# A change to a kernel

A Trainium2 kernel in raw Bass. Each change is traced through the code before it is run; then its result is given, and at the end why.

## The inputs

From the reference program:

~~~python
D_MODEL = 1024
BATCH = 1
SEQ = 256
DEPTH = 1
DEC_BATCH = 8
DEC_SEQ = 1
PAST_LEN = 2048
PAGE_SIZE = 128
A_HEADS = 8
HEAD_DIM = 64
A_WIDTH = A_HEADS * HEAD_DIM
PATTERNS = ((128, 1), (512, 4), (2048, 16))
MAX_WINDOW = 2048
BLOCK = 128
NUM_BUCKETS = 32
MAX_DISTANCE = 2048
SCALE = HEAD_DIM ** -0.5
NEG = -1e30
R_HEADS = 8
R_HEAD = 64
R_WIDTH = R_HEADS * R_HEAD
DECAY_LORA = 64
AAA_LORA = 64
GATE_LORA = 128
GN_EPS = 64e-5
N_RWKV_COLS = 3 * R_WIDTH + DECAY_LORA + AAA_LORA + GATE_LORA
N_IN_COLS = 3 * A_WIDTH + N_RWKV_COLS + 2 * D_MODEL
N_EXPERTS = 32
TOP_K = 4
D_EXPERT = D_MODEL
SWIGLU_LIMIT = 7.0
SWIGLU_ALPHA = 1.702
MOE_BLOCK = 128
RMS_EPS = 1e-6
kernel_name = 'dilated_rwkv7_moe_hybrid_step'
_drawn_inputs = setup_inputs
def setup_inputs(seed: int = 0) -> dict:
    key = jax.random.key(seed)
    ks = iter(jax.random.split(key, 40))
    nrm = lambda shape, scale: jax.random.normal(next(ks), shape, jnp.float32) * scale
    wbuf = min(MAX_WINDOW, PAST_LEN)
    L = DEPTH
    return {
        'x_prompt': nrm((BATCH, SEQ, D_MODEL), 1.0),
        'x_sample': nrm((DEC_BATCH, DEC_SEQ, D_MODEL), 1.0),
        'cache_k': nrm((L, DEC_BATCH, wbuf, A_HEADS, HEAD_DIM), 1.0),
        'cache_v': nrm((L, DEC_BATCH, wbuf, A_HEADS, HEAD_DIM), 1.0),
        'state_wkv': nrm((L, DEC_BATCH, R_HEADS, R_HEAD, R_HEAD), 0.3),
        'state_shift': nrm((L, DEC_BATCH, N_RWKV_COLS), 1.0),
        'rel_bias': nrm((NUM_BUCKETS, A_HEADS), 0.3),
        'ln1': 1.0 + nrm((L, D_MODEL), 0.01),
        'w_in': nrm((L, D_MODEL, N_IN_COLS), D_MODEL ** -0.5),
        'rwkv_mu': jax.random.uniform(next(ks), (L, N_RWKV_COLS), jnp.float32),
        'w0': jax.random.uniform(next(ks), (L, R_WIDTH), jnp.float32, -4.0, 1.0),
        'w_decay_up': nrm((L, DECAY_LORA, R_WIDTH), 0.5 * DECAY_LORA ** -0.5),
        'a0': nrm((L, R_WIDTH), 0.1),
        'w_a_up': nrm((L, AAA_LORA, R_WIDTH), AAA_LORA ** -0.5),
        'w_g_up': nrm((L, GATE_LORA, R_WIDTH), GATE_LORA ** -0.5),
        'k_k': 0.85 + nrm((L, R_WIDTH), 0.05),
        'k_a': 1.0 + nrm((L, R_WIDTH), 0.05),
        'r_k': nrm((L, R_HEADS, R_HEAD), 0.1),
        'gn_w': 1.0 + nrm((L, R_WIDTH), 0.01),
        'gn_b': nrm((L, R_WIDTH), 0.01),
        'w_branch_a': nrm((L, A_WIDTH, D_MODEL), A_WIDTH ** -0.5),
        'w_branch_b': nrm((L, R_WIDTH, D_MODEL), R_WIDTH ** -0.5),
        'w_out': nrm((L, D_MODEL, D_MODEL), D_MODEL ** -0.5),
        'ln2': 1.0 + nrm((L, D_MODEL), 0.01),
        'w_router': nrm((L, D_MODEL, N_EXPERTS), D_MODEL ** -0.5),
        'b_router': nrm((L, N_EXPERTS), 0.01),
        'w_gate_up': nrm((L, N_EXPERTS, D_MODEL, 2 * D_EXPERT), D_MODEL ** -0.5),
        'b_gate_up': nrm((L, N_EXPERTS, 2 * D_EXPERT), 0.01),
        'w_down': nrm((L, N_EXPERTS, D_EXPERT, D_MODEL), D_EXPERT ** -0.5),
        'b_down': nrm((L, N_EXPERTS, D_MODEL), 0.01),
        'ln_f': 1.0 + nrm((D_MODEL,), 0.01),
    }
def setup_inputs(seed=0):
    import zlib
    import numpy as np
    out = dict(_drawn_inputs(seed))
    spreads = {}
    factors = {'ln1': 2.77,
     'gn_w': 21.521,
     'gn_b': 36.812,
     'b_gate_up': 23.156,
     'b_down': 64.0,
     'ln_f': 166.049,
     'ln2': 4.089,
     'b_router': 4.273}
    for name, (base, spread) in spreads.items():
        noise = np.random.default_rng([zlib.crc32(name.encode()), seed]).standard_normal(out[name].shape)
        drawn = base * np.exp(spread * noise) if base else spread * noise
        out[name] = __import__('jax').numpy.asarray(drawn.astype(out[name].dtype))
    for name, factor in factors.items():
        out[name] = (out[name] * factor).astype(out[name].dtype)
    return out
~~~

## The kernel

This version passes the check below. Parts that the changes do not touch are left out, as marked.

~~~python
import concourse.bass as bass
from concourse import mybir
from contextlib import ExitStack
import numpy as np
F32 = mybir.dt.float32
I32 = mybir.dt.int32
ALU = mybir.AluOpType
ACT = mybir.ActivationFunctionType
AX = mybir.AxisListType
D = 1024
S = 256
NB = 8
T = S + NB
ROWS = [128, 128, NB]
NM = len(ROWS)
KD = D // 128
H = 8
# ... lines 18 to 22 left out
CH = 32
NCH = S // CH
NE = 32
FE = 1024
SLOT = 64
OWN = NB
FREE = SLOT - OWN
PASSES = -(-S // FREE)
# ... lines 31 to 39 left out
CONSTS = (("ident", 128), ("ones", 128), ("slots", 128), ("idstack", 64), ("quad", 72), ("head_sum", 128), ("head_mean", 128),
# ... lines 41 to 44 left out
def shape_constants():
# ... lines 46 to 64 left out
    def count(d):
# ... lines 66 to 78 left out
    pr = lambda first, last: [f"pr{n}" for n in range(first, last + 1)]
# ... lines 80 to 108 left out
def build(nc, A, O):
# ... lines 110 to 113 left out
    BG, BU, BY, BX = [bank[j] for j in ("lo1", "ro1", "rk", "ht10")]
    BA = ((bank["ro2"], bank["ro0"]), (bank["lo0"], bank["ht11"]))
    with ExitStack() as ctx:
        def sb(name, n, dt=F32, parts=128):
            return ctx.enter_context(nc.sbuf_tensor(name, [parts, n], dt))
        def sem(name):
            return ctx.enter_context(nc.semaphore(name))
        RING = sb("ring", 24576)
        WORK = sb("work", 28600)
        PS = [ctx.enter_context(nc.psum_tensor(f"ps{b}", [128, 512], F32)) for b in range(8)]
        def view(base, off, *dims):
            n = int(np.prod(dims))
            v = base[:, off:off + n]
            if len(dims) > 1:
                names = "abcd"[:len(dims)]
                v = v.rearrange("p (" + " ".join(names) + ") -> p " + " ".join(names),
                                **{k: d for k, d in zip(names[1:], dims[1:])})
            return v
        def bc(ap, at, n):
            ap = ap.unsqueeze(at)
            shape = list(ap.shape)
            shape[at] = n
            return ap.broadcast_to(shape)
        starts = [sum(w for _, w in CONSTS[:i]) for i in range(len(CONSTS))]
        C = {n: view(WORK, at, w) for (n, w), at in zip(CONSTS, starts)}
        C["before"] = view(WORK, 24320, 128)
# ... lines 140 to 160 left out
        rinv = small(H, 2)
# ... lines 162 to 193 left out
        ssb = view(WORK, 22792, 2, 384)
# ... lines 195 to 219 left out
        natC = view(RING, 20480 + 2048, 2, 512)
        natB = view(RING, 20480 + 3072, 2, 512)
        aA, aAT, aL1T, aL2T, aAuk, aBrk, aBrb, aA2, aA2T, aI, aIm = arr
        AV = aL1T
        HG = view(RING, 1024 * 10, 2, 2, 4, 128)
# ... lines 225 to 231 stand in the diff
        YT = view(WORK, 20744 + 6176, 4, T)
        e4w = view(WORK, 20744 + 4096, 4, T)
        dtmp = view(WORK, 20744 + 1024, NCH, 4, 64)
        UNIT = [view(RING, 4096 * 5, 4096), view(RING, 4096 * 2, 4096), view(RING, 4096 * 3, 4096), view(WORK, KEPT, 4096),
                view(WORK, 13256, 4096), view(RING, 4096 * 4, 4096), view(WORK, 24504, 4096), view(RING, 0, 4096),
                view(RING, 4096, 4096), view(WORK, 4616, 4096)]
        acc = view(WORK, 4616, NM, D)
        gsamp = view(WORK, 8712, PASSES * NE)
        accs = view(WORK, 8872, 512)
# ... lines 241 to 246 left out
        eps2, sq2, rs2, lss2, most, thr, marks = [kept(n) for n in (1, 3, 3, 1, 1, PASSES, PASSES)]
# ... lines 248 to 263 left out
        sel = place(2, 2, SLOT)
        selgT = place(256)
        pick = place(SLOT)
        gsT = place(NB)
# ... lines 268 to 273 left out
        posx = place(2, PASSES * NE + 2)
        gate = place(NM, NE)
# ... lines 276 to 284 left out
        actT = place(4, 128)
        yS = place(512)
        selg = place(2, 128)
        lgT = sg[:, 0:264]
        place = places(12232, 13256)
        selgT_e = [place(256), selgT]
# ... lines 291 to 296 stand in the diff
        SEM = {}
        def S_(name):
            if name not in SEM:
                SEM[name] = sem(name)
            return SEM[name]
# ... lines 302 to 306 left out
        def psum(job, *dims, parts=128):
            return view(PS[bank[job]], 0, *dims)[:parts]
# ... lines 309 to 318 left out
            def ready(self, ins, name, n=1):
                ins.then_inc(S_(name), 1)
                self.eng.wait_ge(S_(name), n)
# ... lines 322 to 327 left out
        def _(sp):
            def load(dst, src, name):
                sp.dma_start(dst, src).then_inc(S_(name), 16)
            def wait_pe(job):
                sp.wait_ge(full[bank[job]], turn[job])
            for m in range(2):
                load(X[:, m, :], A["x_prompt"][0, m * 128:(m + 1) * 128, :], f"ld_x{m}")
            load(X[:NB, 2, :], A["x_sample"][:, 0, :], "ld_x2")
            load(C["ident"], A["c_mats"][:, 0:128], "ld_ident")
            row = lambda name, n: A[name].rearrange("l (c p) -> (l c) p", p=128)
            load(par[P_LN1:P_LN1 + 8, :], row("ln1", 8), "ld_ident")
            def load_win(i, part=""):
                c0, n = {"": (0, 768), "a": (0, 384), "b": (384, 384), "but last": (0, 640)}[part]
                src = A["w_in"][0, :, GROUPS[i] * 768 + c0:GROUPS[i] * 768 + c0 + n].rearrange("(k p) n -> p k n", p=128)
                load(WIN[i % 2][:, :, c0:c0 + n], src, f"ld_win0{part}" if part in ("a", "b") else f"ld_win_{i % 2}")
            load_win(0, "a")
            for name, at, n in (("rwkv_mu", P_MU, CR), ("w0", P_W0, 4), ("a0", P_A0, 4),
                                ("k_k", P_KK, 4), ("k_a", P_KA, 4), ("gn_w", P_GW, 4), ("gn_b", P_GB, 4)):
                load(par[at:at + n, :], row(name, n), "ld_par")
            load(par[P_RK:P_RK + 4, :], A["r_k"][0].rearrange("(c a) d -> c (a d)", a=2), "ld_par")
            load(ss[:NB * CR, :], A["state_shift"][0].rearrange("b (c p) -> (b c) p", p=128), "ld_ss")
            load_win(0, "b")
            load(WORK[:, 128:EARLY], A["c_mats"][:, 128:EARLY], "ld_mats")
            load_win(1)
            load(wlora[0:64, 0, :], A["w_decay_up"][0], "ld_lora")
            load(wlora[64:128, 0, :], A["w_a_up"][0], "ld_lora")
            load(wlora[:, 1, :], A["w_g_up"][0], "ld_lora")
            load(relb[:32, :], A["rel_bias"], "ld_bias")
            load(hot_p[:32], A["c_hot_p"], "ld_bias")
            load(log_p[:H], A["c_log_p"], "ld_bias")
            load(hot_s[:32], A["c_hot_s"], "ld_bias")
            load(log_s[:64], A["c_log_s"], "ld_bias")
            cuts = ((0, 128, 1920, 1), (1, 96, 1536, 4), (2, 96, 0, 16))
            def load_cached(dst, src, b, name):
                for t, n, first, step in cuts:
                    rows = src[0, b, first:first + step * (n - 1) + 1:step].rearrange("s h d -> s (h d)")
                    load(dst[:n, t, :], rows, name)
            def load_new(dst, new, b, name):
                load(dst[96:97, 2, :], new[b:b + 1, 2, :], name)
            def load_v(v):
                load_cached(Kb[v % 4], A["cache_v"], v, f"ld_v{v // 4}")
                load_new(Kb[v % 4], vn, v, f"ld_v{v // 4}")
            def load_k(b):
                load_cached(Kb[b % 4], A["cache_k"], b, f"ld_k{b % 4}")
            def load_q(i):
                load(qB[i], qn_d[2 * i:2 * i + 2].unsqueeze(0).broadcast_to([128, 2, 512]), f"ld_qB{i}")
            sp.wait_ge(S_("pool_early"), 1)
# ... lines 375 to 378 left out
            sp.wait_ge(S_("st_qn"), 16)
# ... lines 380 to 382 left out
            after(sp, "kn2")
# ... lines 384 to 391 left out
            load(own, A["c_own"], "ld_own")
            for m in range(2):
                sp.dma_start(O["pk"][0, 0, m * 128:(m + 1) * 128].rearrange("s h d -> s (h d)"), kn[:, m, :]).then_inc(S_("st_out"), 16)
            sp.dma_start(O["sk"][0, :, 0].rearrange("b h d -> b (h d)"), kn[:NB, 2, :]).then_inc(S_("st_out"), 16)
            for b in range(4, NB):
                sp.wait_ge(S_("s_red"), b - 3)
                load_k(b)
                load_new(Kb[b % 4], kn, b, f"ld_k{b % 4}")
            after(sp, "vn2")
            for m in range(2):
                sp.dma_start(O["pv"][0, 0, m * 128:(m + 1) * 128].rearrange("s h d -> s (h d)"), vn[:, m, :]).then_inc(S_("st_out"), 16)
            sp.dma_start(O["sv"][0, :, 0].rearrange("b h d -> b (h d)"), vn[:NB, 2, :]).then_inc(S_("st_out"), 16)
            wait_pe("pr17")
            load_win(4)
            for v in range(4):
                sp.wait_ge(S_("s_red"), v + 5)
# ... lines 408 to 413 left out
            after(sp, "sv")
            load(wa, A["w_branch_a"][0].rearrange("(k p) n -> p k n", p=128), "ld_wa")
            load(wb, A["w_branch_b"][0].rearrange("(k p) n -> p k n", p=128), "ld_wb")
# ... lines 417 to 419 left out
            load(last_win, A["w_in"][0, :, 41 * 128:42 * 128].rearrange("(k p) n -> p k n", p=128), "ld_win_1")
            wait_pe("s7")
            sp.wait_ge(S_("st_sv"), 16)
            for vh in range(2):
                for b in range(NB):
                    p0 = vh * 64 + b * H
                    load(svec[p0:p0 + H], sv_d[b].rearrange("x (h d) -> h x d", h=H), "ld_svec")
            after(sp, "st7")
            load(wo, A["w_out"][0].rearrange("(k p) n -> p k n", p=128), "ld_wo")
            sp.wait_ge(S_("ld_ysn"), 16)
            wgu = A["w_gate_up"][0]
            wdn = A["w_down"][0]
            def load_pairs(count, first, used, least=1):
# ... lines 433 to 438 stand in the diff
                            src = wgu[bass.ds(first + j, 1), u * 256:(u + 1) * 256, :].rearrange("a (p j) n -> p (a j n)", j=2)
                        else:
                            j, u = 2 * i + (x - 8) // 2, x % 2
                            src = wdn[bass.ds(first + j, 1), u * 512:(u + 1) * 512, :].rearrange("a (p j) n -> p (a j n)", j=4)
                        sp.dma_start(UNIT[n % HOMES], src).then_inc(S_(f"ld_u{n % HOMES}"), 16)
            with sp.Fori(0, 3) as t:
                load_pairs(5, sp.snap(t * 10), sp.snap(t * 60))
            load_pairs(1, 30, 180)
            sp.wait_ge(S_("npass"), 1)
            passes = sp.value_load(npass[0:1, 0:1], min_val=1, max_val=PASSES)
            with sp.If(passes > 1):
                with sp.Fori(1, passes) as p:
                    with sp.Fori(0, 3) as t:
                        load_pairs(5, sp.snap(t * 10), sp.snap(p * (6 * NE) + t * 60), HOMES)
                    load_pairs(1, 30, sp.snap(p * (6 * NE) + 180))
            sp.wait_ge(S_("unit_used"), sp.snap(passes * (6 * NE) + (HOMES + 183 - 6 * NE)))
            load(lnfb, A["ln_f"].unsqueeze(0).broadcast_to([128, D]), "ld_lnf")
            for m in range(2):
                for g in range(2):
                    sp.wait_ge(S_("y"), 2 * m + g + 1)
                    sp.dma_start(O["yp"][0, m * 128:(m + 1) * 128, g * 512:(g + 1) * 512], acc[:, m, g * 512:(g + 1) * 512]).then_inc(S_("st_y"), 16)
            sp.wait_ge(S_("st_y"), 16 * 4)
        @block.scalar
        def _(act):
            A_ = Chain(act, "act_step")
            def evacuate(job, dst, src, func=ACT.Copy, **kw):
                take(act, job)
                A_.free(nc.scalar.activation(dst, src, func, **kw), job)
            act.wait_ge(S_("eps"), 1)
            A_(nc.scalar.activation(rs1[:1, 0:1], eps[:1], ACT.Sqrt))
            for m in range(NM):
                n = ROWS[m]
                act.wait_ge(S_(f"ld_x{m}"), 16)
                A_(nc.scalar.activation(XS[:n, m, :], X[:n, m, :], ACT.Square, accum_out=sq1[:n, m:m + 1]))
                A_.ready(nc.scalar.activation(rs1[:n, m:m + 1], sq1[:n, m:m + 1], ACT.Sqrt, bias=eps[:n], scale=1.0 / D), "rms1", m + 1)
                if m == 0:
                    evacuate("ln1T", parT[:, P_LN1:P_LN1 + 8], psum("ln1T", 8))
            for m in range(NM):
# ... lines 477 to 479 left out
                for c in range(4):
                    ins = nc.scalar.activation(hT[:, 4 + c, m * 128:m * 128 + n], psum(job, 4, n)[:, c], ACT.Copy,
                                               scale=parT[:, P_LN1 + 4 + c:P_LN1 + 5 + c])
                    A_.free(ins, job) if c == 3 else A_(ins)
# ... lines 484 to 492 left out
            def natural(name, dst):
                for m in range(NM):
                    evacuate(f"{name}{m}", dst[:ROWS[m], m, :], psum(f"{name}{m}", 512, parts=ROWS[m]))
# ... lines 496 to 506 left out
            def exponents(h):
                act.wait_ge(S_("scores"), h + 1)
                for t, (c0, c1) in enumerate(((0, 128), (128, 384))):
                    v = ssb[:, h % 2, c0:c1]
                    ins = nc.scalar.activation(v, v, ACT.Exp, bias=negm[:, h, t:t + 1], accum_out=lsum[:, h, t:t + 1])
                    A_.ready(ins, "probs", 2 * h + t + 1)
# ... lines 513 to 541 left out
            for c in range(4):
# ... lines 543 to 546 left out
                dst = scanX[:, c * NCH:(c + 1) * NCH, CH:2 * CH]
# ... lines 548 to 553 left out
            act.wait_ge(S_("st_out"), 16 * 6)
# ... lines 555 to 564 left out
            A_.ready(nc.scalar.activation(r3(e[1]), prv, ACT.Exp, scale=-DECAY), "decays", 2)
            A_.ready(nc.scalar.activation(r3(e[2]), cur, ACT.Exp, scale=DECAY), "decays", 3)
            act.wait_ge(S_("rest_sum"), 1)
            A_.ready(nc.scalar.activation(e[3], e[3], ACT.Exp, scale=-DECAY), "decays", 4)
            A_.ready(nc.scalar.activation(svT[:, :, 0, :].rearrange("p b c -> p c b"), sgs, ACT.Exp, scale=-DECAY), "decays", 5)
# ... lines 570 to 573 left out
            for m in range(2):
                for k, dst in (("tV", natV), ("tK", natK), ("tC", natC), ("tB", natB)):
                    evacuate(f"{k}{m}", dst[:, m, :], psum(f"{k}{m}", 512))
# ... lines 577 to 580 left out
            for k, dst in (("A2T", aA2T), ("X1T", aA), ("X", aA2), ("XT", aA2T), ("LX", aAT), ("LX2", aA2), ("AV", AV)):
                for pr in range(2):
                    evacuate(f"{k}{pr}", dst[:, pr], psum(f"{k}{pr}", 2, 4, 64))
# ... lines 584 to 588 left out
            def chunk_inputs(m):
                for c in range(4 * m, 4 * m + 4):
                    if c == 0:
                        evacuate("TZ0", stc[0], psum("TZ0", 2, 4, 64)[:, 1])
                    else:
                        take(act, f"TZ{c}")
                        A_.ready(nc.scalar.activation(Zc[:, c], psum(f"TZ{c}", 2, 4, 64)[:, 1], ACT.Copy), "z_out", c)
            chunk_inputs(0)
            chunk_inputs(1)
            A_(nc.scalar.activation(lss[:1], eps[:1], ACT.Sqrt))
            evacuate("wkv", wkvn[:64], psum("wkv", 4, 128, parts=64))
            for c in range(4):
                after(act, f"mu{c}")
                A_.ready(nc.scalar.activation(e4w[:, c, :], YT[:, c, :], ACT.Square), "y_sq", c + 1)
            for c in range(4):
                evacuate(f"va{c}", e4w[:, c, :], psum(f"va{c}", T), ACT.Sqrt, bias=gn_eps)
            act.dma_start(O["pwkv"][0, 0].rearrange("(c a) v k -> v c a k", a=2),
                          wkvn[:64].rearrange("p c (a k) -> p c a k", a=2)).then_inc(S_("st_out"), 16)
            def rms2(i):
                m = MORDER[i]
                n = ROWS[m]
                if m == 1:
                    after(act, "wo10")
                    A_.ready(nc.scalar.activation(h2[:, m, 0:512], acc[:, m, 0:512], ACT.Square, accum_out=sqh[:, 0, 0:1]), "sq_first", 1)
                    after(act, "wo11")
                    A_(nc.scalar.activation(h2[:, m, 512:D], acc[:, m, 512:D], ACT.Square, accum_out=sq2[:, m:m + 1]))
                    act.wait_ge(S_("ms_first"), 1)
                    A_.ready(nc.scalar.activation(rs2[:, m:m + 1], sq2[:, m:m + 1], ACT.Sqrt, bias=sqh[:, 0, 1:2], scale=1.0 / D), "rms2", i + 1)
                    return
                after(act, "wo2" if m == 2 else "wo01")
                A_(nc.scalar.activation(h2[:n, m, :], acc[:n, m, :], ACT.Square, accum_out=sq2[:n, m:m + 1]))
                A_.ready(nc.scalar.activation(rs2[:n, m:m + 1], sq2[:n, m:m + 1], ACT.Sqrt, bias=eps2[:n], scale=1.0 / D), "rms2", i + 1)
# ... lines 621 to 623 left out
            act.wait_ge(S_("st_out"), 16 * 7)
# ... lines 625 to 627 left out
            for g in range(2):
                A_.ready(nc.scalar.activation(accs[g * 64:g * 64 + NB], acc[:NB, 2, g * 512:(g + 1) * 512], ACT.Copy), "samp_x", g + 1)
# ... lines 630 to 634 left out
            A_(nc.scalar.activation(lss2[:1], eps2[:1], ACT.Exp))
            h2_T(1)
            def route_exp(i):
# ... lines 638 to 640 left out
                A_.ready(nc.scalar.activation(rexp[:n, m, :], lgt[:n, m, 0:NE], ACT.Exp, bias=ngm[:n, m:m + 1]), "r_exp", i + 1)
# ... lines 642 to 645 left out
            for g in range(2):
                nc.scalar.activation(gsT[g * 64:g * 64 + NE], PS[BX][0:NE, 0:NB], ACT.Copy).then_inc(S_("gate_s_out"), 1)
            route_exp(2)
            def gathered(half, count, b):
                act.wait_ge(S_("xg_full"), count)
                nc.scalar.activation(XG[:, half, :, :, OWN:SLOT],
                                     PS[b][:, :].rearrange("p (c e s) -> p c e s", c=4, e=2)[:, :, :, OWN:SLOT], ACT.Copy)\
                  .then_inc(S_("xgT_out"), 1)
            for h_ in range(2):
                for e_ in range(2):
# ... lines 656 to 663 stand in the diff
            def sigmoid(it):
                act.wait_ge(S_("gt"), it + 1)
                nc.scalar.activation(sg, gt, ACT.Sigmoid, scale=ALPHA).then_inc(S_("sg"), 1)
            def act_transposed(it):
                act.wait_ge(S_("actT_full"), it + 1)
                nc.scalar.activation(actT, PS[BX][:, :].rearrange("p (c s) -> p c s", c=4), ACT.Copy).then_inc(S_("actT_out"), 1)
            def expert_rows(it, used):
                act.wait_ge(S_("samp_out"), it + 1)
                act.wait_ge(S_("unit_used"), used)
                nc.scalar.activation(yS, PS[BY][:, :], ACT.Copy).then_inc(S_("y_out"), 1)
            with act.Fori(0, passes) as p:
                with act.Fori(0, NE // 2) as pair:
                    pr = act.snap(p * (NE // 2) + pair)
                    gathered(1, pr * 2 + 2, BY)
                    sigmoid(pr * 2)
                    act.wait_ge(S_("selgT_full"), pr + 1)
                    nc.scalar.activation(selgT_e[0], PS[BY][:, 0:256], ACT.Copy)
                    nc.scalar.activation(selgT_e[1], PS[BY][:, 256:512], ACT.Copy).then_inc(S_("selgT_out"), 1)
                    act_transposed(pr * 2)
                    gathered(0, pr * 2 + 3, BX)
# ... lines 684 to 687 left out
            A_(nc.scalar.activation(lss2[:1], eps2[:1], ACT.Sqrt))
            for m in range(2):
                act.wait_ge(S_("cmb_full"), m + 1)
                for g in range(2):
                    A_.ready(nc.scalar.activation(h2[:, m, g * 512:(g + 1) * 512], PS[BA[m][g]][:, :], ACT.Square,
                                                  accum_out=sqh[:, m, 0:1] if g == 0 else sq2[:, m:m + 1]), "sq_half", 2 * m + g + 1)
                act.wait_ge(S_("sq_sum"), m + 1)
                A_.ready(nc.scalar.activation(rs2[:, m:m + 1], sq2[:, m:m + 1], ACT.Sqrt, bias=sqh[:, m, 1:2], scale=1.0 / D), "rms3", m + 1)
                if m == 0:
                    act.wait_ge(S_("samp_ms"), 1)
                    A_.ready(nc.scalar.activation(rss, PS[BX][:, 0:1], ACT.Sqrt, bias=eps2, scale=1.0 / D), "samp_rms", 1)
            for g in (1, 0):
                act.wait_ge(S_("y_samp"), 2 - g)
                if g:
                    act.wait_ge(S_("samp_rs"), 1)
                    A_(nc.scalar.activation(accs[64:64 + NB], accs[64:64 + NB], ACT.Copy, scale=rss[64:64 + NB]))
                act.dma_start(O["ys"][:, 0, g * 512:(g + 1) * 512], accs[g * 64:g * 64 + NB]).then_inc(S_("st_samp"), 16)
            act.wait_ge(S_("st_samp"), 32)
        @block.gpsimd
        def _(pool):
# ... lines 708 to 712 left out
            G_.ready(nc.gpsimd.tensor_copy(relb64[:32], bc(relb[:32], 1, NB)), "pool_early", 2)
            pool.wait_ge(S_("rows_out"), 1)
            pool.dma_start(bvec_d, bc(bvec[:H], 1, BROWS)).then_inc(S_("bias_rows"), 16)
# ... lines 716 to 721 left out
            for b in range(NB):
# ... lines 723 to 725 left out
                G_.ready(nc.gpsimd.tensor_tensor(Kb[b % 4], Kb[b % 4],
                                                 bc(qB[b // 2][:, b % 2, :], 1, 3), ALU.mult), "pool_prod", b + 1)
# ... lines 728 to 730 left out
            sw = A["state_wkv"][0].rearrange("b h v k -> (b h) v k")
            ow = O["swkv"][0].rearrange("b h v k -> (b h) v k")
            pool.wait_ge(full[bank["s7"]], turn["s7"])
            over_v = lambda t: bc(t, 1, 16)
            over_k = lambda t: bc(t, 2, E64)
            vw, vk, vb_, vkr, vv, vr_ = range(6)
            for q in range(2):
# ... lines 738 to 748 left out
                for vh in range(2):
                    ps_ = slice(vh * 64, vh * 64 + 64)
                    v0 = vh * 32 + q * 16
                    G_(tt(S1t[ps_], over_k(svec[ps_, vv, v0:v0 + 16]), over_v(svec[ps_, vkr]), ALU.mult))
                G_(tt(S1, S1, S1t, ALU.add))
# ... lines 754 to 758 left out
                pool.wait_ge(S_("st_S"), 32 * (q + 1))
            pool.dma_start(ys_d.rearrange("a r v -> (a r) v"), ysm.rearrange("p a b -> p (a b)")).then_inc(S_("st_S"), 16)
            pool.wait_ge(S_("st_S"), 32 * 2 + 16)
            pool.dma_start(ysn[:NB * 4].rearrange("r (h a v) -> r h a v", h=2, a=2),
                           ys_d.rearrange("a (r h) v -> r h a v", h=2)).then_inc(S_("ld_ysn"), 16)
# ... lines 764 to 773 stand in the diff
            load(wr.rearrange("p (u j) e -> p u j e", j=2), A["w_router"][0].rearrange("(u p j) e -> p u j e", p=128, j=2), "ld_router")
            load(brow_r, A["b_router"].broadcast_to([128, NE]), "ld_router")
# ... lines 776 to 785 stand in the diff
            rows = [slice(g * 64, g * 64 + NB) for g in range(2)]
            G_.ready(tt(accs[rows[1]], accs[rows[1]], lnfb[rows[1], 512:D], ALU.mult), "y_samp", 1)
            G_(tt(accs[rows[0]], accs[rows[0]], lnfb[rows[0], 0:512], ALU.mult))
            pool.wait_ge(S_("samp_rs"), 1)
            G_.ready(nc.gpsimd.tensor_scalar(accs[rows[0]], accs[rows[0]], rss[rows[0]], None, ALU.mult), "y_samp", 2)
        @block.vector
        def _(dve):
            V = Chain(dve, "dve_step")
            v = nc.vector
            def tt(out, a, b, op):
                return v.tensor_tensor(out, a, b, op)
            def parc(at, n=4, width=T):
                return bc(parT[:, at:at + n], 2, width)
# ... lines 799 to 812 left out
            V.free(tt(bvec[:H], psum("bvp", NREL, parts=H), log_p[:H], ALU.add), "bvp")
            take(dve, "bvs")
            V.free(tt(biasS[:64], psum("bvs", NKEY, parts=64), log_s[:64], ALU.add), "bvs")
            V.ready(v.memset(mcount, 0.0), "rows_out", 1)
            def score(h):
                take(dve, f"s{h}")
                if h >= 2:
                    take(dve, f"pt{h - 2}")
                w = ssb[:, h % 2, :]
                V.free(v.scalar_tensor_tensor(w, psum(f"s{h}", 384), SCALE, B3[:, h, :], ALU.mult, ALU.add), f"s{h}")
                V(v.tensor_reduce(negm[:, h, 0:1], w[:, 0:128], AX.X, ALU.max, negate=True))
                V.ready(v.tensor_reduce(negm[:, h, 1:2], w[:, 128:384], AX.X, ALU.max, negate=True), "scores", h + 1)
# ... lines 825 to 833 stand in the diff
                V.ready(v.tensor_reduce(scs[:, :, b * H:(b + 1) * H], src, AX.X, ALU.add),
                        "s_red", b + 1)
            def own_columns(g):
                if g == 0:
                    dve.wait_ge(S_("ld_own"), 16)
                take(dve, f"pv{g}")
                V.free(tt(pvm[:, g, :], psum(f"pv{g}", 512), own, ALU.mult), f"pv{g}")
            def bonus(c):
                take(dve, f"bo{c}")
                V.free(tt(bT[:, c, :], psum(f"bo{c}", T), vT[:, c, :], ALU.mult), f"bo{c}")
                V(v.tensor_scalar(bT[:, c, :], bT[:, c, :], parT[:, P_GB + c:P_GB + c + 1], None, ALU.add))
# ... lines 845 to 847 left out
            def shifted(first, last):
# ... lines 849 to 854 left out
                return tt(w, w, r, ALU.add)
# ... lines 856 to 872 left out
            V.free(v.scalar_tensor_tensor(s64[:64], psum("sst", NKEY, parts=64), SCALE, biasS[:64], ALU.mult, ALU.add), "sst")
# ... lines 874 to 896 left out
            src, dst = scanX, scanY
            for i, reach in enumerate((1, 2, 4, 8, 16)):
                ins = tt(dst[:, :, CH:2 * CH], src[:, :, CH:2 * CH], src[:, :, CH - reach:2 * CH - reach], ALU.add)
                V.ready(ins, "scan_done", 1) if i == 4 else V(ins)
                src, dst = dst, src
# ... lines 902 to 908 left out
            V(v.scalar_tensor_tensor(e4w, aT, -1.0, kT, ALU.add, ALU.mult))
# ... lines 910 to 914 left out
            V(tt(kT, kT, e4w, ALU.add))
# ... lines 916 to 1038 left out
            for c in range(4):
# ... lines 1040 to 1043 left out
                V(v.scalar_tensor_tensor(y, y, parT[:, P_GW + c:P_GW + c + 1], bT[:, c, :], ALU.mult, ALU.add))
# ... lines 1045 to 1047 left out
            for d in range(KD):
                merge("mb", 1, d)
                V.ready(tt(mixT[:, d, :], sgT[:, d, :], sgT[:, KD + d, :], ALU.add), "mix", d + 1)
            for t, value in ((eps2, 1e-6), (lgt, BIG), (posx, 0.0), (yS, 0.0), (thr, 1.0), (gsamp, 0.0), (accs, 0.0)):
                V(v.memset(t, value))
            for b in range(PASSES):
                V(v.memset(marks[:, b:b + 1], float(FREE * b) if b else -1.0))
            V.ready(v.memset(selgT, 0.0), "moe_zero", 1)
            chosen = C["quad"][:, 32:32 + NE + 1]
            V.ready(v.tensor_scalar(pick, C["ones"][:, 0:SLOT], chosen[:, 0:1], None, ALU.mult), "pick", 1)
            def residual(m, halves=(0, 1)):
# ... lines 1059 to 1061 left out
                if m == 2:
                    take(dve, "wo2")
                    for j in range(4):
                        ins = tt(a(j % 2), PS[bank["wo2"]][32 * j:32 * j + n, :], x(j % 2) if j < 2 else a(j % 2), ALU.add)
                        V.free(ins, "wo2") if j == 3 else V(ins)
                else:
                    for g in halves:
                        take(dve, f"wo{m}{g}")
                        V.free(tt(a(g), psum(f"wo{m}{g}", 512, parts=n), x(g), ALU.add), f"wo{m}{g}")
            def norm2(i):
# ... lines 1072 to 1075 left out
                if m == 1:
                    for g in range(2):
                        q = slice(g * 512, (g + 1) * 512)
# ... lines 1079 to 1082 left out
            def route(i):
# ... lines 1084 to 1086 left out
                V.free(tt(lgt[:n, m, 0:NE], psum(f"ro{m}", NE, parts=n), brow_r[:n], ALU.add), f"ro{m}")
# ... lines 1088 to 1091 left out
            dve.wait_ge(S_("ld_acc"), 48)
            residual(0, (0,))
            residual(2)
            dve.wait_ge(S_("ld_ln2"), 16)
# ... lines 1096 to 1100 left out
            V.ready(v.tensor_scalar(sqh[:, 0, 1:2], sqh[:, 0, 0:1], 1.0 / D, 1e-6, ALU.mult, ALU.add), "ms_first", 1)
            residual(1, (1,))
            def gates(i):
                m = MORDER[i]
                n = ROWS[m]
                dve.wait_ge(S_("r_exp"), i + 1)
                V(tt(gate[:n, m, :], rexp[:n, m, :], selr[:n, m, :], ALU.mult))
                V(v.tensor_reduce(gsum[:n, m:m + 1], gate[:n, m, :], AX.X, ALU.add))
                V(v.reciprocal(gsum[:n, m:m + 1], gsum[:n, m:m + 1]))
                V.ready(v.tensor_scalar(gate[:n, m, :], gate[:n, m, :], gsum[:n, m:m + 1], None, ALU.mult), "gate", i + 1)
            dve.wait_ge(S_("ld_router"), 48)
# ... lines 1112 to 1116 left out
            gates(0)
# ... lines 1118 to 1120 left out
            for q in (0, 64):
                V(v.tensor_copy(gsamp[q:q + NB, 0:NE], PS[BX][q:q + NB, 64:64 + NE]))
            take(dve, "rk")
            for m in range(2):
                V(v.scalar_tensor_tensor(posx[:, m, 0:NE], psum("rk", 3, NE)[:, m, :], 1.0, selr[:, m, :], ALU.add, ALU.mult))
            V.ready(tt(sel, bc(C["slots"].rearrange("p (e s) -> p e s", e=2), 1, 2), bc(posx[:, :, 0:2], 3, SLOT), ALU.is_equal), "sel", 1)
            V.free(v.tensor_reduce(most, psum("rk", 3, NE)[:, 2, :], AX.X, ALU.max), "rk")
# ... lines 1128 to 1139 stand in the diff
            def activate(it, used):
                dve.wait_ge(S_("unit_used"), used)
                v.tensor_scalar(gt, PS[BG][:, :], LIMIT, None, ALU.min).then_inc(S_("gt"), 1)
                v.tensor_scalar(up, PS[BU][:, :], LIMIT, -LIMIT, ALU.min, ALU.max).then_inc(S_("up"), 1)
                dve.wait_ge(S_("gt"), it + 1)
                dve.wait_ge(S_("up"), it + 1)
                v.scalar_tensor_tensor(up, up, 1.0, gt, ALU.add, ALU.mult).then_inc(S_("upgt"), 1)
# ... lines 1147 to 1149 left out
            def pick_bias(e_, ex):
                v.tensor_scalar(pick_e[e_], C["ones"][:, 0:SLOT], chosen[:, bass.ds(ex, 1)], None,
                                ALU.mult).then_inc(S_("pick"), 1)
            def sample_rows(it):
                dve.wait_ge(S_("y_out"), it + 2)
                dve.wait_ge(S_("samp_out"), it + 1)
                v.scalar_tensor_tensor(accs, yS, gsamp[:, bass.ds(it, 1)], accs, ALU.mult, ALU.add).then_inc(S_("samp_out"), 1)
            with dve.Fori(0, passes) as p:
                with dve.Fori(0, NE // 2) as pair:
# ... lines 1159 to 1162 left out
                    for n in range(4):
                        v.tensor_scalar(sel[:, n // 2, n % 2, :], C["slots"][:, 0:SLOT], posx[:, n // 2, bass.ds(it0 + 2 + n % 2, 1)], None,
                                        ALU.is_equal).then_inc(S_("sel_next"), 1)
                    pick_bias(1, ex0 + 1)
                    for e_ in range(2):
                        for m in range(2):
                            v.tensor_scalar(selg_e[e_][:, m, :], C["slots"], posx[:, m, bass.ds(it0 + e_, 1)],
                                            gate[:, m, bass.ds(ex0 + e_, 1)], ALU.is_equal, ALU.mult).then_inc(S_("selg"), 1)
# ... lines 1171 to 1176 left out
            last = dve.snap(passes * NE)
            dve.wait_ge(S_("samp_out"), last + 1)
            V(tt(gt, accs, accs, ALU.mult))
            V.ready(v.tensor_reduce(sqs, gt, AX.X, ALU.add), "samp_sq", 1)
            def sum_squares(m):
                dve.wait_ge(S_("sq_half"), 2 * m + 1)
                V.ready(v.tensor_scalar(sqh[:, m, 1:2], sqh[:, m, 0:1], 1.0 / D, 1e-6, ALU.mult, ALU.add), "sq_sum", m + 1)
            def norm3(m, g):
                a = acc[:, m, g * 512:(g + 1) * 512]
                v.scalar_tensor_tensor(a, PS[BA[m][g]][:, :], rs2[:, m:m + 1], lnfb[:, g * 512:(g + 1) * 512], ALU.mult, ALU.mult)\
# ... lines 1187 to 1201 left out
        def _(pe):
# ... lines 1203 to 1208 left out
            def transposes(job, pieces, width, parts=128):
                give(job)
                for n, src in enumerate(pieces):
                    rows = src.shape[0]
                    last = nc.tensor.transpose(PS[bank[job]][:parts, n * width:n * width + rows], src, C["ident"][:rows, :rows])
# ... lines 1214 to 1248 left out
            def turn_probs(h):
                pe.wait_ge(S_("pn"), h + 1)
# ... lines 1251 to 1512 left out
            pe.sem_inc(S_("unit_used"), 2)
# ... lines 1514 to 1520 left out
            for c in range(4):
                pe.wait_ge(S_("obT"), c + 1)
                if c == 2:
                    after(pe, "ma7")
                    pe.sem_inc(S_("unit_used"), 1)
                if c == 3:
                    pe.sem_inc(S_("unit_used"), 2)
# ... lines 1528 to 1552 left out
            def logits(job, at, n, token, ks=range(KD)):
                for k in ks:
                    rows = slice(32 * (k % 4), 32 * (k % 4) + NE)
                    last = mm(PS[bank[job]][rows, at:at + n], wr[:, k, :], h2T[:, k, token:token + n], start=k < 4, stop=k >= 4)
                return last
            def gate_scores(m, at):
                n = ROWS[m]
                give(f"ro{m}")
                done(mm(psum(f"ro{m}", NE, parts=n), lgT[:, at:at + n], C["quad"][:, 32:32 + NE], start=True, stop=True), f"ro{m}")
            def bank_free(b):
                pe.wait_ge(evac[b], max(turn[j] for j in jobs if bank[j] == b))
            def open_sum(m, g):
                bank_free(BA[m][g])
                return mm(PS[BA[m][g]][:, :], C["ident"], acc[:, m, g * 512:(g + 1) * 512], start=True, stop=False)
            out_projection(0, 0)
            after(pe, "mb7")
            pe.sem_inc(S_("unit_used"), 2)
            give("wo2")
            for k in range(4):
                for j in range(4):
                    kk, g = 2 * k + j // 2, j % 2
                    last = mm(PS[bank["wo2"]][32 * j:32 * j + NB, :], mixT[:, kk, S:T], wo[:, kk, g * 512:(g + 1) * 512],
# ... lines 1575 to 1580 left out
            def first_logits():
                pe.wait_ge(S_("ld_router"), 48)
# ... lines 1583 to 1593 left out
            pe.sem_inc(S_("unit_used"), 2)
# ... lines 1595 to 1605 left out
            mm(rk[:, 0, :], C["before"], selr[:, 0, :], start=True, stop=False)
            mm(rk[:, 1, :], C["ones"], selr[:, 0, :], start=False, stop=False)
            mm(rk[:, 2, :], C["ones"], selr[:, 0, :], start=False, stop=False)
            after(pe, "lo1")
            gate_scores(1, 128 + NB)
            pe.wait_ge(S_("gate"), 1)
            bank_free(BX)
            nc.tensor.transpose(PS[BX][0:NE, 0:NB], gate[:NB, 2, :], C["ident"][:NB, :NB])
            for g in range(2):
                last = mm(PS[BX][g * 64:g * 64 + 64, 64:64 + NE], C["idstack"][0:NB, 0:64], gate[:NB, 2, :], start=True, stop=True)
# ... lines 1616 to 1618 left out
            pe.wait_ge(S_("sel_r"), 3)
            mm(rk[:, 1, :], C["before"], selr[:, 1, :], start=False, stop=False)
            done(mm(rk[:, 2, :], C["ones"], selr[:, 1, :], start=False, stop=True), "rk")
            def gather(half, b):
                for c in range(4):
                    for m in range(2):
# ... lines 1625 to 1659 stand in the diff
                for m in range(2):
# ... lines 1661 to 1669 stand in the diff
                        act_T(pr * 2 + 1)
                    if e_ and k == 4:
                        pe.wait_ge(S_("actT_out"), pr * 2 + 2)
                        pe.wait_ge(S_("sel_next"), pr * 4 + 4)
# ... lines 1674 to 1679 stand in the diff
                    n, w0 = 12 * i + 4 * e_ + k // 2, (k % 2) * 2048
                    if k % 2 == 0:
                        pe.wait_ge(S_(f"ld_u{n % HOMES}"), landed[n % HOMES >= 2] + 16 * (n // HOMES + 1))
                    lhs = XG[:, k // 4, k % 4, e_, :]
                    for bnk, base in ((BG, 0), (BU, 1024)):
                        for g in range(2):
                            last = mm(PS[bnk][g * 64:g * 64 + 64, :], lhs,
# ... lines 1687 to 1689 left out
            def act_T(count):
                pe.wait_ge(S_("act"), count)
                for c in range(4):
                    last = nc.tensor.transpose(PS[BX][:, c * 128:(c + 1) * 128], up[:, c:512:4], C["ident"])
                last.then_inc(S_("actT_full"), 1)
            def down(i, e_, landed, ks=range(KD)):
                for k in ks:
# ... lines 1697 to 1699 left out
                    lhs = actT[:, k % 4, (k // 4) * 64:(k // 4) * 64 + 64]
                    for g in range(2):
                        w0 = (k % 4) * 1024 + g * 512
                        last = mm(PS[BY][g * 64:g * 64 + 64, :], lhs, UNIT[n % HOMES][:, w0:w0 + 512], start=k == 0, stop=k == KD - 1)
                    if k % 4 == 3:
                        last.then_inc(S_("unit_used"), 1)
            def expert_pair(i, pr, landed):
                gate_up(i, 0, pr, landed)
                combine(pr + 1, pr * 2 + 1, selgT_e[1])
                pe.wait_ge(S_("selg"), pr * 4 + 4)
                for n in range(4):
# ... lines 1711 to 1722 stand in the diff
                combine(pr + 2, pr * 2 + 2, selgT_e[0])
                pe.wait_ge(S_("actT_out"), pr * 2 + 3)
                down(i, 1, landed)
            with pe.Fori(0, passes) as p:
                landed = [pe.snap(p * 320), pe.snap(p * 304)]
                for i in range(NE // 2):
                    expert_pair(i, pe.snap(p * (NE // 2) + i), landed)
            end = pe.snap(passes * NE)
            pe.wait_ge(S_("selgT_out"), pe.snap(passes * (NE // 2)) + 1)
            pe.wait_ge(S_("y_out"), end + 1)
            for m in range(2):
                for g in range(2):
                    q = slice(g * 64, g * 64 + 64)
                    last = mm(PS[BA[m][g]][:, :], selgT[q, m * 128:(m + 1) * 128], yS[q, :], start=False, stop=True)
                last.then_inc(S_("cmb_full"), 1)
            pe.wait_ge(S_("samp_sq"), 1)
            for g in range(2):
                last = mm(PS[BX][g * 64:g * 64 + 64, 0:1], C["idstack"][:, 0:64], sqs, start=True, stop=True)
            last.then_inc(S_("samp_ms"), 1)
_INS = ["x_prompt", "x_sample", "cache_k", "cache_v", "state_wkv", "state_shift", "rel_bias", "ln1", "w_in", "rwkv_mu",
        "w0", "w_decay_up", "a0", "w_a_up", "w_g_up", "k_k", "k_a", "r_k", "gn_w", "gn_b", "w_branch_a", "w_branch_b",
        "w_out", "ln2", "w_router", "b_router", "w_gate_up", "b_gate_up", "w_down", "b_down", "ln_f"]
# ... lines 1745 to 1747 left out
def kernel(**inputs):
# ... lines 1749 to 1753 left out
    A = {n[3:]: nc.dram_tensor(n, a.shape, mybir.dt.from_np(a.dtype), kind="ExternalInput").ap() for n, a in arrays.items()}
    O = {n: nc.dram_tensor(f"out_{n}", shape, F32, kind="ExternalOutput").ap() for n, shape in _OUTS}
    build(nc, A, O)
    r = run_bass_kernel_spmd(nc, [arrays], core_ids=[0])
    return tuple(r.results[0][f"out_{n}"] for n, _ in _OUTS)
~~~

## The check

Each version is built for the chip and then run in the instruction-level simulator with its race detector on. The run must end, and the outputs must be finite and agree with the reference within bounds. A version can fail by a data race, a semaphore race, a deadlock, NaN or inf, wrong values, a read of memory that it has not written, or a refusal by the build. The simulator fills memory that was never written with NaN and refuses most reads of bytes that still belong to an earlier tile. The race detector takes semaphore waits and drains, with what follows from them, as order. Queue order serves between TensorE's matmuls and transposes, except in the row-tile case below; on another engine it does not order a compute instruction's write after an earlier compute instruction's read, whatever the distance. It also counts as data races, when nothing orders them, two engines on one PSUM bank and 32-partition quadrant, reads included; two matmuls from different row tiles of one tiling mode into one bank and quadrant; and two Pool instructions in which different Q7 cores both read or both write the same 16 partitions, the cores being counted from each operand's start partition. A wait on an engine's compute instruction covers its earlier compute instructions. Most reads of SBUF or PSUM bytes last written under another tensor's name are refused, padding included.

## Change 1, to the kernel above

~~~diff
--- before.py
+++ after.py
@@ -225,7 +225,7 @@
         TT = view(RING, 0, NCH, 4, 64)
         Zc = view(RING, 1024 * 4, NCH, 4, 64)
         stc = [view(RING, 1024 * 8 + 256 * i, 4, 64) for i in range(NCH)]
-        wkvn = view(WORK, 10184, 4, 128)
+        wkvn = view(WORK, 20744, 4, 128)
         wa = view(RING, 12288, 4, D)
         wb = view(RING, 16384, 4, D)
         wo = view(RING, 0, KD, D)
@@ -291,6 +291,7 @@
         selg_e = [selg, place(2, 128)]
         ebias = place(512)
         pick_e = [pick, view(WORK, 9384, SLOT)]
+        ebias0 = actT.rearrange("p c s -> p (c s)")
         npass = sb("npass", 1, I32)
         full = [sem(f"bank{b}_full") for b in range(8)]
         evac = [sem(f"bank{b}_evacuated") for b in range(8)]
@@ -433,6 +434,10 @@
                 for i in range(count):
                     for x in range(12):
                         n = 12 * i + x
+                        if n == 3:
+                            sp.wait_ge(S_("ld_acc"), 48)
+                            sp.wait_ge(S_("ld_ln2"), 16)
+                            sp.wait_ge(S_("ld_router"), 48)
                         sp.wait_ge(S_("unit_used"), used + max(n + 1, least))
                         if x < 8:
                             j, u = 2 * i + x // 4, x % 4
@@ -656,8 +661,8 @@
                     A_(nc.scalar.activation(XG[:, h_, :, e_, 0:OWN], h2T[:, 4 * h_:4 * h_ + 4, S:T], ACT.Copy))
             gathered(0, 1, BX)
             act.wait_ge(S_("gateT_full"), 1)
-            A_(nc.scalar.activation(selgT[0:NE], PS[BY][0:NE, 0:256], ACT.Copy))
-            nc.scalar.activation(selgT[64:64 + NE], PS[BY][0:NE, 0:256], ACT.Copy).then_inc(S_("selgT_out"), 1)
+            A_(nc.scalar.activation(selgT[0:NE], PS[BX][0:NE, 0:256], ACT.Copy))
+            nc.scalar.activation(selgT[64:64 + NE], PS[BX][0:NE, 0:256], ACT.Copy).then_inc(S_("selgT_out"), 1)
             act.wait_ge(S_("npass"), 1)
             nc.scalar.activation(lss2[:1], lss2[:1], ACT.Copy).then_inc(S_("y_out"), 1)
             passes = act.value_load(npass[0:1, 0:1], min_val=1, max_val=PASSES)
@@ -764,10 +769,14 @@
             def load(dst, src, name):
                 pool.dma_start(dst, src).then_inc(S_(name), 16)
             pool.wait_ge(S_("obT"), 4)
-            pool.wait_ge(S_("st_out"), 16 * 7)
             for m in range(2):
                 load(h2[:, m, :], A["x_prompt"][0, m * 128:(m + 1) * 128, :], "ld_acc")
             load(h2[:NB, 2, :], A["x_sample"][:, 0, :], "ld_acc")
+            pool.wait_ge(S_("st_out"), 16 * 7)
+            def load_biases(dst, name):
+                for i in range(2):
+                    for g in range(2):
+                        load(dst[(2 * i + g) * NE:(2 * i + g + 1) * NE, :], A["b_gate_up"][0, :, i * FE + g * 512:i * FE + (g + 1) * 512], name)
             pool.wait_ge(S_("mix"), KD)
             load(ln2b, A["ln2"].broadcast_to([128, D]), "ld_ln2")
             load(C["before"], A["c_mats"][:, EARLY:EARLY + 128], "ld_router")
@@ -776,10 +785,9 @@
             pool.wait_ge(S_("moe_zero"), 1)
             for g in range(2):
                 load(yS[g * 64:g * 64 + NE, :], A["b_down"][0, :, g * 512:(g + 1) * 512], "ld_bdown")
+            load_biases(ebias0, "ld_ebias0")
             pool.wait_ge(full[bank["ht21"]], turn["ht21"])
-            for i in range(2):
-                for g in range(2):
-                    load(ebias[(2 * i + g) * NE:(2 * i + g + 1) * NE, :], A["b_gate_up"][0, :, i * FE + g * 512:i * FE + (g + 1) * 512], "ld_ebias")
+            load_biases(ebias, "ld_ebias")
             pool.wait_ge(S_("st_sh"), 32)
             pool.wait_ge(S_("ld_lnf"), 16)
             pool.wait_ge(S_("samp_sq"), 1)
@@ -825,9 +833,8 @@
             def normalise(h):
                 dve.wait_ge(S_("probs"), 2 * h + 2)
                 V(v.reciprocal(rinv[:, h, :], lsum[:, h, :]))
-                V(v.tensor_scalar(ssb[:, h % 2, 0:128], ssb[:, h % 2, 0:128], rinv[:, h, 0:1], None, ALU.mult))
-                V.ready(v.tensor_scalar(ssb[:, h % 2, 128:384], ssb[:, h % 2, 128:384], rinv[:, h, 1:2], None, ALU.mult),
-                        "pn", h + 1)
+                V(tt(ssb[:, h % 2, 0:128], ssb[:, h % 2, 0:128], bc(rinv[:, h, 0], 1, 128), ALU.mult))
+                V.ready(tt(ssb[:, h % 2, 128:384], ssb[:, h % 2, 128:384], bc(rinv[:, h, 1], 1, 256), ALU.mult), "pn", h + 1)
             def reduce_b(b):
                 dve.wait_ge(S_("pool_prod"), b + 1)
                 src = Kb[b % 4].rearrange("p t (h d) -> p t h d", h=H)
@@ -1128,12 +1135,12 @@
             V(v.tensor_scalar(thr, marks, most, None, ALU.is_lt))
             V(v.tensor_reduce(most, thr, AX.X, ALU.add))
             V.ready(v.tensor_copy(npass[:, :], most), "npass", 1)
+            gates(1)
+            gates(2)
             dve.wait_ge(S_("samp_bias"), 1)
             dve.wait_ge(S_("samp_x"), 2)
-            V(tt(accs[0:NB], PS[BU][0:NB, :], accs[0:NB], ALU.add))
-            V.ready(tt(accs[64:64 + NB], PS[BU][64:64 + NB, :], accs[64:64 + NB], ALU.add), "samp_out", 1)
-            gates(1)
-            gates(2)
+            V(tt(accs[0:NB], PS[BY][0:NB, :], accs[0:NB], ALU.add))
+            V.ready(tt(accs[64:64 + NB], PS[BY][64:64 + NB, :], accs[64:64 + NB], ALU.add), "samp_out", 1)
             for b in range(1, PASSES):
                 V(v.tensor_scalar(posx[:, :, b * NE:(b + 1) * NE], posx[:, :, 0:NE], float(-FREE * b), None, ALU.add))
             passes = dve.value_load(npass[0:1, 0:1], min_val=1, max_val=PASSES)
@@ -1625,35 +1632,32 @@
                         last = mm(PS[b][:, c * 128:(c + 1) * 128], h2[:, m, half * 512 + (c // 2) * 256 + c % 2:half * 512 + (c // 2 + 1) * 256:2],
                                   sel[:, m].rearrange("p e s -> p (e s)"), start=m == 0, stop=m == 1)
                 last.then_inc(S_("xg_full"), 1)
-            def bias(count, pick):
+            def bias(count, pick, ebias):
                 pe.wait_ge(S_("pick"), count)
                 for i, g in ((0, 0), (1, 1), (0, 1), (1, 0)):
                     q = slice((2 * i + g) * NE, (2 * i + g + 1) * NE)
                     mm(PS[(BG, BU)[i]][g * 64:g * 64 + 64, :], pick[q, :], ebias[q, :], start=True, stop=False)
-            def first_bias(i):
-                bank_free((BG, BU)[i])
-                for g in range(2):
-                    q = slice((2 * i + g) * NE, (2 * i + g + 1) * NE)
-                    mm(PS[(BG, BU)[i]][g * 64:g * 64 + 64, :], pick[q, :], ebias[q, :], start=True, stop=False)
+            pe.wait_ge(S_("ld_ebias0"), 64)
+            bank_free(BG)
+            bank_free(BU)
+            bias(1, pick, ebias0)
+            pe.wait_ge(S_("sel"), 1)
+            gather(0, BX)
+            pe.wait_ge(S_("npass"), 1)
+            passes = pe.value_load(npass[0:1, 0:1], min_val=1, max_val=PASSES)
             pe.wait_ge(S_("gate_s_out"), 2)
             pe.wait_ge(S_("ld_bdown"), 32)
-            bank_free(BU)
+            bank_free(BY)
             for g in range(2):
                 q = slice(g * 64, g * 64 + NE)
-                last = mm(PS[BU][g * 64:g * 64 + NB, :], gsT[q], yS[q, :], start=True, stop=True)
+                last = mm(PS[BY][g * 64:g * 64 + NB, :], gsT[q], yS[q, :], start=True, stop=True)
             last.then_inc(S_("samp_bias"), 1)
-            pe.wait_ge(S_("pick"), 1)
-            pe.wait_ge(S_("ld_ebias"), 64)
-            first_bias(0)
-            pe.wait_ge(S_("sel"), 1)
-            gather(0, BX)
-            pe.wait_ge(S_("samp_out"), 1)
-            first_bias(1)
-            bank_free(BY)
+            pe.wait_ge(S_("xgT_out"), 1)
             pe.wait_ge(S_("gate"), 3)
             for m in range(2):
-                last = nc.tensor.transpose(PS[BY][0:NE, m * 128:(m + 1) * 128], gate[:, m, :], C["ident"])
+                last = nc.tensor.transpose(PS[BX][0:NE, m * 128:(m + 1) * 128], gate[:, m, :], C["ident"])
             last.then_inc(S_("gateT_full"), 1)
+            pe.sem_inc(S_("actT_out"), 1)
             def combine(selgT_ready, y_ready, selgT):
                 pe.wait_ge(S_("selgT_out"), selgT_ready)
                 pe.wait_ge(S_("y_out"), y_ready)
@@ -1661,9 +1665,6 @@
                     for g in range(2):
                         q = slice(g * 64, g * 64 + 64)
                         mm(PS[BA[m][g]][:, :], selgT[q, m * 128:(m + 1) * 128], yS[q, :], start=False, stop=False)
-            pe.wait_ge(S_("npass"), 1)
-            passes = pe.value_load(npass[0:1, 0:1], min_val=1, max_val=PASSES)
-            pe.sem_inc(S_("actT_out"), 1)
             def gate_up(i, e_, pr, landed):
                 for k in range(KD):
                     if e_ and k == 2:
@@ -1674,6 +1675,7 @@
                         gather(0, BX)
                     if e_ == 0 and k == 2:
                         pe.wait_ge(S_("y_out"), pr * 2 + 1)
+                        pe.wait_ge(S_("samp_out"), pr * 2 + 1)
                         gather(1, BY)
                     if e_ == 0 and k % 4 == 0:
                         pe.wait_ge(S_("xgT_out"), pr * 2 + 1 + k // 4)
@@ -1711,12 +1713,13 @@
                     last = nc.tensor.transpose(PS[BY][:, n * 128:(n + 1) * 128], selg_e[n // 2][:, n % 2, :], C["ident"])
                 last.then_inc(S_("selgT_full"), 1)
                 pe.wait_ge(S_("up"), pr * 2 + 1)
-                bias(pr * 2 + 2, pick_e[1])
+                pe.wait_ge(S_("ld_ebias"), 64)
+                bias(pr * 2 + 2, pick_e[1], ebias)
                 gate_up(i, 1, pr, landed)
                 pe.wait_ge(S_("selgT_out"), pr + 2)
                 down(i, 0, landed, range(0, 4))
                 pe.wait_ge(S_("up"), pr * 2 + 2)
-                bias(pr * 2 + 3, pick_e[0])
+                bias(pr * 2 + 3, pick_e[0], ebias)
                 down(i, 0, landed, range(4, KD))
                 pe.wait_ge(S_("xgT_out"), pr * 2 + 3)
                 act_T(pr * 2 + 2)
~~~

### Trace

**Step 1. The hunks in order.**
- `wkvn` moves from WORK 10184 to WORK 20744..21256.
- `ebias0` is a new flat view [128, 512] of `actT`.
- SP at `n == 3` waits for `ld_acc` 48, `ld_ln2` 16 and `ld_router` 48.
- ACT reads the transposed gates from BX instead of BY.
- Pool issues the `h2` loads before `st_out` 112, adds `load_biases`, and fills `ebias0` before the `ht21` wait.
- DVE `normalise` uses `tensor_tensor` with a broadcast `rinv`.
- DVE runs `gates(1)` and `gates(2)` before the sample rows, which come from BY instead of BU.
- PE reorders its prologue: the first bias reads `ebias0`, `gather(0, BX)` comes earlier, the sample bias goes to BY and the gate transposes to BX.
- `gather(1, BY)` also waits for `samp_out`, and the pair loop waits for `ld_ebias` 64.

**Step 2. `wkvn` and the `h2` loads.** ACT writes `wkvn`, then the `pwkv` DMA reads it and raises `st_out` to 112. Can a unit load overwrite 20744..21256 first? UNIT[6] starts at 24504, UNIT[4] ends at 17352, and UNIT[9] ends at 8712. Only UNIT[3], at `KEPT`, has a start that the printed lines do not give. Its first load follows `ld_ln2` 16, and Pool issues that load after `pool.wait_ge(S_("st_out"), 16 * 7)`. The new wait therefore puts UNIT[3] behind the store. The full DMA count means landed data, as the Trainium skill's DMA page states. The printed neighbours, `dtmp` at 21768, `ssb` at 22792 and `e4w` at 24840, do not meet the 512 columns. What else sits at 20744 is left out. The `h2` loads still follow `obT` 4, and with `wkvn` gone from 10184 the old `st_out` wait need not guard them.

**Step 3. Can the SP wait hang?** `ld_acc` has three loads (48), `ld_ln2` one (16), and `ld_router` three: `before`, `wr`, `brow_r` (48). Pool needs `obT` 4, `st_out` 112 and `mix` 8 first. All come before the expert loop, and none needs unit 3. Later trips of the Fori find the waits already met.

**Step 4. `normalise`.** `rinv[:, h, 0]` has shape [128]. `bc(..., 1, 128)` makes [128, 128] with step 0, matching `ssb[:, h % 2, 0:128]`; the other half gives [128, 256]. Both inputs are in SBUF from partition 0, so they start in one quadrant. The reciprocal precedes through `V`, the same chain that ordered the pointer scalar. The values are the same product.

**Step 5. `ebias0`.** Four loads write partitions 0..127 in blocks of 32, each 512 wide, and `ld_ebias0` reaches 64. PE waits for 64, then `bias(1, pick, ebias0)` reads slices that match the fill. Can ACT overwrite `actT` first? `act_transposed(0)` waits for `actT_full` 1, raised by a later PE transpose. PE completes matmuls in program order, so the bias reads are over. Later biases read `ebias` after 64. Both tiles share WORK, so no name changes. Where `actT` starts, and so which earlier tiles it overlays, is in lines left out. The neighbouring `yS` is already zeroed before `moe_zero`, and Pool waits for that.

**Step 6. First bias in PSUM.** `bank_free(BG)` and `bank_free(BU)` precede it. For BG, row tile 0 writes partitions 0..63 and row tile 32 writes 64..127. For BU, row tiles 64 and 96 also write disjoint halves. No two row tiles meet in one bank and quadrant. BU no longer carries sample rows, so its old `samp_out` guard is no longer needed.

**Step 7. BX ahead of `gate_s_out`.** Formerly PE waited for `gate_s_out` 2 before `gather(0, BX)`; now the gather comes first. Can ACT still be reading `PS[BX][0:NE, 0:NB]` for `gsT`? The wait left before the gather is `sel` 1, from DVE. DVE reads `PS[BX][q:q + NB, 64:64 + NE]` just before making `sel`, so its own reads are covered. The ACT and DVE reads meet in bank BX, quadrant 0, where even two reads collide, so some wait orders that pair in the passing version. The DVE copies carry no named semaphore of their own, while ACT raises `gate_s_out`. The natural order is ACT first and DVE waiting on it, which makes `sel` cover both. That wait would be in lines 1118 to 1120, left out. The printed text alone does not show it, so this stays the least certain order.

**Step 8. BX gate transposes.** PE waits for `xgT_out` 1, which ACT raises after draining the gather, then for `gate` 3. ACT reads BX after `gateT_full` and raises `selgT_out` to 1. The next PE write to BX is `act_T(1)` inside `gate_up(i, 1, ...)`. It follows `combine(pr + 1, ...)`, which waits for `selgT_out` 1 in pair 0. The ACT reads are finished by then.

**Step 9. BY.** `bank_free(BY)` covers the evacuation of `rk`. The two sample matmuls write quadrants 0 and 2, and DVE reads after `samp_bias`. `gather(1, BY)` in pair 0 waits for `y_out` 1 and `samp_out` 1, so the DVE reads are over.

**Step 10. Can the new `samp_out` wait hang?** For pair 7 it asks for 15, that is `sample_rows(0..13)`. Each call raises the count by one and there is one first increment. The final `samp_out` wait of `passes * NE + 1` directly follows the loop, so each trip must hold its own two calls. Pair 6 thus finishes 13 before DVE needs the gates of pair 7. The last pair of one pass asks for 31, after calls 0..29. No cycle forms.

**Step 11. Prologue deadlock check.** DVE runs `gates(1)` and `gates(2)` after `npass`; they need `r_exp` 2 and 3. ACT issues `route_exp(2)` before `gathered(0, 1, BX)`. PE needs `pick`, `sel`, `npass`, `gate_s_out`, `ld_bdown`, `xgT_out` 1 and `gate` 3. None waits for a later PE instruction. The moved `actT_out` increment still precedes its first wait in the loop.

**Step 12. Weighing.** No printed line gives a certain fault. The riskiest new access is `gather(0, BX)` before `gate_s_out`. It is held by `sel`, if DVE reads BX after ACT, as the shared quadrant makes likely. The hidden overlays at 20744 and `actT` are second. The change adds matching waits for the other moved buffers, so the forecast is that it will pass.

Verdict before the run: it passes the check (chance of passing: 75 in 100).

### Result

The version passed the check.

## Why change 1 passed

A near version failed with a semaphore race:

~~~text
SemaphoreRace: PE (I-5309) waits for semaphore $232 ld_ebias >= 64, which can be met by Pool (I-2125) (incremented it to 16), Pool (I-2126) (incremented it to 32), Pool (I-2127) (incremented it to 48), Pool (I-2128) (incremented it to 64) and also by Pool (I-2130) (incremented it to 80), Pool (I-2131) (incremented it to 96), Pool (I-2132) (incremented it to 112), Pool (I-2133) (incremented it to 128): on hardware the wait may pass after either.
~~~

From that version to this one:

~~~diff
--- before.py
+++ after.py
@@ -774,8 +774,8 @@
             load(h2[:NB, 2, :], A["x_sample"][:, 0, :], "ld_acc")
             pool.wait_ge(S_("st_out"), 16 * 7)
-            def load_biases(dst):
+            def load_biases(dst, name):
                 for i in range(2):
                     for g in range(2):
-                        load(dst[(2 * i + g) * NE:(2 * i + g + 1) * NE, :], A["b_gate_up"][0, :, i * FE + g * 512:i * FE + (g + 1) * 512], "ld_ebias")
+                        load(dst[(2 * i + g) * NE:(2 * i + g + 1) * NE, :], A["b_gate_up"][0, :, i * FE + g * 512:i * FE + (g + 1) * 512], name)
             pool.wait_ge(S_("mix"), KD)
             load(ln2b, A["ln2"].broadcast_to([128, D]), "ld_ln2")
@@ -786,7 +786,7 @@
             for g in range(2):
                 load(yS[g * 64:g * 64 + NE, :], A["b_down"][0, :, g * 512:(g + 1) * 512], "ld_bdown")
-            load_biases(ebias0)
+            load_biases(ebias0, "ld_ebias0")
             pool.wait_ge(full[bank["ht21"]], turn["ht21"])
-            load_biases(ebias)
+            load_biases(ebias, "ld_ebias")
             pool.wait_ge(S_("st_sh"), 32)
             pool.wait_ge(S_("ld_lnf"), 16)
@@ -1638,5 +1638,5 @@
                     q = slice((2 * i + g) * NE, (2 * i + g + 1) * NE)
                     mm(PS[(BG, BU)[i]][g * 64:g * 64 + 64, :], pick[q, :], ebias[q, :], start=True, stop=False)
-            pe.wait_ge(S_("ld_ebias"), 64)
+            pe.wait_ge(S_("ld_ebias0"), 64)
             bank_free(BG)
             bank_free(BU)
@@ -1714,5 +1714,5 @@
                 last.then_inc(S_("selgT_full"), 1)
                 pe.wait_ge(S_("up"), pr * 2 + 1)
-                pe.wait_ge(S_("ld_ebias"), 128)
+                pe.wait_ge(S_("ld_ebias"), 64)
                 bias(pr * 2 + 2, pick_e[1], ebias)
                 gate_up(i, 1, pr, landed)
~~~

The change fills `b_gate_up` twice from the same Pool queue: four DMAs into `ebias0`, then four into `ebias`. Between them stands only `pool.wait_ge(full[bank["ht21"]], turn["ht21"])`, which waits on TensorE and not on the first four DMAs, so all eight may be in flight.

What keeps it right is the separate names: `load_biases(ebias0, "ld_ebias0")` and `load_biases(ebias, "ld_ebias")`. Each semaphore receives 4 × 16 = 64, so a wait for 64 is met only when all four of its own loads have landed.

The near version counted both fills on `ld_ebias`. PE I-5309 waited for 64, and the message says this can be met by I-2125 to I-2128 (16 to 64) and also by I-2130 to I-2133 (80 to 128). That wait is likely `pe.wait_ge(S_("ld_ebias"), 64)` before the first bias; the wait for 128 needs all eight.

The deciding rule is in the message and in the Trainium skill's DMA page: DMAs finish independently, and two in flight on one semaphore can fill each other's count. On a chip the first bias could then read `ebias0` before it has fully landed (not run).

The trace in hindsight. The forecast was right. Step 5 decided the real risk, though only by counting: `ld_ebias0` reaches 64, and later biases read `ebias` after 64 on their own semaphore. It did not say why two names are needed, and step 12 put the greatest risk elsewhere, on `gather(0, BX)`.

The recounts hold: 48 for `ld_router`, 17352 for the end of UNIT[4], 15 and 31 for `samp_out`.

Step 7 guessed at the DVE wait before its BX reads; step 2 lacked `KEPT` and the other tenants of 20744; step 5 lacked earlier occupants of `actT`; step 10 inferred where `sample_rows` is called. The pass settles these doubts for the checker on this run, not for the chip.

To carry over. When a change adds a second group of DMAs like an earlier one, check that nothing lets both groups be in flight on one semaphore while a wait expects only the first group's count.
